# Two-layer transformer: attention, seven-product squared-ReLU MLP, gated layer embeddings

A Trainium2 kernel in Tile, and a series of changes to it. Each change is traced through the code, then its result is given.

For each of `DEPTH` layers the kernel runs an attention mixer, an MLP and a gated embedding step, with the residual kept in `hall`. Each operand of `mm3` is split into a high and a low F32R part, and `mm3` accumulates three matmuls per product in PSUM. The MLP walks four chunks: `up` makes seven slices per tile in `u` and rounds them into `uh` and `ul`, and `down` multiplies them by weights and weight sums; `put` builds the sums in place and `take` splits both into `wh` and `wl` tiles. ScalarE does the copies and activations, VectorE most sums and subtractions, and DMAs load weights and gather partial results in `part_d`. Tile derives the waits from the tile accesses and the slots of each tag, and `order` adds edges that fix the schedule further.

## The inputs

The reference program's inputs, by name, type and shape:

~~~text
x: float32 [1, 512, 1024]
p: float32 [2, 1, 512, 256]
t5_table: float32 [32, 16]
w_in_even: float32 [1, 1024, 3072]
w_out_even: float32 [1, 1024, 1024]
lambda_q1: float32 [1, 64]
lambda_k1: float32 [1, 64]
lambda_q2: float32 [1, 64]
lambda_k2: float32 [1, 64]
subln_g: float32 [1, 128]
w_in_odd: float32 [1, 1024, 3072]
w_out_odd: float32 [1, 1024, 1024]
norm_mix_g: float32 [2, 1024]
norm_mlp_g: float32 [2, 1024]
w_mlp_up: float32 [2, 1024, 4096]
w_mlp_down: float32 [2, 4096, 1024]
norm_ple_g: float32 [2, 1024]
w_ple_gate: float32 [2, 1024, 1024]
w_ple_proj: float32 [2, 256, 1024]
final_norm_g: float32 [1024]
~~~

## The kernel

This version passes the check below. Parts that the changes do not touch are left out, as marked.

~~~python
import math
from contextlib import ExitStack
from itertools import chain
import numpy as np
import concourse.bass as bass
import concourse.tile as tile
from concourse import mybir
from concourse.masks import make_identity
from concourse._compat import with_exitstack
F32 = mybir.dt.float32
F32R = mybir.dt.float32r
I32 = mybir.dt.int32
AF = mybir.ActivationFunctionType
ALU = mybir.AluOpType
AX = mybir.AxisListType
P = 128
D = 1024
S = 512
KT = D // P
QT = S // P
HD = 64
FF = 4 * D
PLE = 256
DEPTH = 2
NORM_EPS = 1e-6
SUBLN_EPS = 1e-5
LAMBDA_INIT = 0.8 - 0.6 * math.exp(-0.3 * 0)
BIG = 1e30
UL = 640
LOAD = (3, 1)
SHIFT = 96
COMBINE = ((0,), (1,), (2, 3), ())
WARM = 10
PVLAG = 2
GROUPS = ((2, 3, 0, 1), (0, 1, 2, 3))
SEVEN = {(1, 0), (1, 1), (1, 2), (2, 0), (2, 1), (2, 2), (3, 0), (3, 1)}
def _bucket(dist):
    n = np.maximum(dist, 0)
    nf = np.maximum(n, 1).astype(np.float32)
    large = 16 + (np.log(nf / np.float32(16)) / np.float32(math.log(8.0)) * np.float32(16)).astype(np.int32)
    return np.where(n < 16, n, np.minimum(large, 31))
# ... lines 42 to 61 left out
):
    nc = tc.nc
    uid = [0]
    def nm(s):
        uid[0] += 1
        return f"{s}_{uid[0]}"
    cpool = ctx.enter_context(tc.tile_pool(name="cpool", bufs=1))
    dpool = ctx.enter_context(tc.tile_pool(name="dpool", bufs=1, space=bass.MemoryType.DRAM))
    wpool = ctx.enter_context(tc.tile_pool(name="wpool", bufs=2))
    apool = ctx.enter_context(tc.tile_pool(name="apool", bufs=8))
    spool = ctx.enter_context(tc.tile_pool(name="spool", bufs=8))
    psum = ctx.enter_context(tc.tile_pool(name="psum", bufs=2, space=bass.MemoryType.PSUM))
    def const(shape, name, dtype=F32):
        return cpool.tile(shape, dtype, tag=name, name=name)
    T_BUFS = {"rs0": 1, "rs1": 1, "e": 5, "tmp": 1, "tmp2": 3}
    mix = []
    def t2k(tag, pool=None, dtype=F32):
        return (pool or (mix[0] if tag in ("tmp", "tmp2") else spool)).tile([P, S], dtype, tag=tag, name=nm(tag), bufs=T_BUFS.get(tag, 2))
    def col(name="c"):
        return mix[1].tile([P, 6], F32, tag="col", name=nm(name), bufs=10)
    PS_BUFS = {"mm": 2, "sc": 2, "tp": 2, "pv": 2}
    def ps(tag):
        return psum.tile([P, S], F32, tag=tag, name=nm(tag), bufs=PS_BUFS[tag])
    wide = ["mm", "mm", "sc", "sc", "tp", "tp", "pv", "pv"]
    wide_i = [0]
    def ps_wide():
        t = ps(wide[wide_i[0] % 8])
        wide_i[0] += 1
        return t
    lo_eng = [nc.gpsimd]
    def wload(src):
        raw = wpool.tile([P, src.shape[-1]], F32, tag="raw", name=nm("raw"), bufs=2)
        load[:] = [nc.sync.dma_start(raw, src).ins]
        return raw
    load = []
    def wsplit(raw, i, nk, n, pool=None):
        bufs = 4
        hi = (pool or wpool).tile([P, nk, n], F32R, tag="wh", name=nm("wh"), bufs=bufs)
        lo = (pool or wpool).tile([P, nk, n], F32R, tag="wl", name=nm("wl"), bufs=bufs)
# ... lines 101 to 111 left out
    def block(src, nk, n):
        raw = wload(src)
        return [wsplit(raw, i, nk, n) for i in range(src.shape[-1] // (nk * n))]
    warm_end = []
    def mm3(acc, lh, ll, rh, rl, start, stop, again=False):
        mm = nc.tensor.matmul(acc, lh, rh, start=start, stop=False, skip_group_check=again)
        if warm_end:
            order(mm.ins, warm_end.pop())
        nc.tensor.matmul(acc, lh, rl, start=False, stop=False, skip_group_check=again)
        return mm.ins, nc.tensor.matmul(acc, ll, rh, start=False, stop=stop, skip_group_check=again).ins
    def lin(acc, wh, wl, ahl, k0, nk, start=True, stop=True):
        for k in range(nk):
            ah, al = ahl[k0 + k]
            mm3(acc, wh[:, k], wl[:, k], ah, al, start and k == 0, stop and k == nk - 1)
    def lin_units(accs, ws, ahl, k0, nk, outer):
        pairs = [(i, k) for k in range(nk) for i in range(len(accs))] if outer else \
            [(i, k) for i in range(len(accs)) for k in range(nk)]
        for i, k in pairs:
            ah, al = ahl[k0 + k]
            mm3(accs[i], ws[i][0][:, k], ws[i][1][:, k], ah, al, k == 0, k == nk - 1)
            yield 2.0
    def run(units):
        for _ in units:
            pass
    LEAD = 8.0
    def interleave(units, total, steps):
        spent, at = -LEAD, 0
        for cost in units:
            spent += cost
            while at < len(steps) and at * (total - LEAD) < spent * len(steps):
                steps[at]()
                at += 1
        for step in steps[at:]:
            step()
    last_split, last_lo = [], []
    def split_tile(src, scale=None, bufs=8, behind=()):
        hi = apool.tile([P, S], F32R, tag="hi", name=nm("hi"), bufs=bufs)
        lo = apool.tile([P, S], F32R, tag="lo", name=nm("lo"), bufs=bufs)
        if scale is None:
            a = nc.scalar.activation(hi, src, AF.Copy)
            b = nc.vector.tensor_tensor(lo, src, hi.bitcast(F32), op=ALU.subtract)
            for later, earlier in zip((a, b), behind):
                order(later.ins, earlier)
        else:
            last_split[:] = [nc.scalar.activation(hi, src, AF.Copy, scale=scale).ins]
            last_lo[:] = [nc.vector.scalar_tensor_tensor(lo, src, scale, hi.bitcast(F32), op0=ALU.mult, op1=ALU.subtract).ins]
        return hi, lo
# ... lines 159 to 168 left out
    nc.vector.memset(eps_s, SUBLN_EPS)
    def rsqrt(y, t, mean, eps, eps_t, scale=1.0, tables=None):
        ln = nc.scalar.activation(y, mean, AF.Ln, bias=eps_t, scale=scale)
        if tables is not None:
            order(ln.ins, tables)
        ex = nc.scalar.activation(y, y, AF.Exp, scale=-0.5)
        nc.vector.tensor_tensor(t, y, y, op=ALU.mult)
        nc.vector.scalar_tensor_tensor(t, mean, eps / scale, t, op0=ALU.add, op1=ALU.mult)
        root[:] = [ex.ins, nc.vector.scalar_tensor_tensor(y, t, 3.0 / scale, y, op0=ALU.subtract, op1=ALU.mult).ins]
    root = []
    def use_tables(after):
        ins = nc.scalar.preload_act_table_set("natural_log_exp_and_others").ins
        for a in after:
            order(ins, a)
        return ins
    def order(later, earlier):
        tc.add_manual_dep(
            later, earlier.name,
            mybir.DependencyInfo(mybir.DependencyClass.NoSync, mybir.DependencyReason.DATA),
            reason="activation tables")
    late_add, gate = [], []
    class Norm:
        def __init__(self, kind, layer):
            self.kind, self.layer, self.hl, self.acc, self.adds = kind, layer, {}, None, []
        def done(self, k, stats=True, dma=None, defer=None):
            self.hl[k] = split_tile(h[k], gcol(self.kind, self.layer, k))
            if stats:
                self.stats(k, dma=dma, defer=defer)
        def stats(self, k, after=(), dma=None, defer=None):
            sq = dma if dma is not None and self.acc is not None else t2k("e" if self.acc else f"rs{(self.kind + self.layer) % 2}")
            act = nc.scalar.activation(sq, h[k], AF.Square)
# ... lines 200 to 210 left out
            else:
                add = nc.vector.tensor_tensor(self.acc, self.acc, sq, op=ALU.add)
                self.adds.append(add.ins)
                for a in late_add:
                    order(add.ins, a)
        def finish(self, tables=None, tag="tp"):
            mp = ps(tag)
            hi, lo = t2k("e", dtype=F32R), t2k("e", dtype=F32R)
            nc.scalar.activation(hi, self.acc, AF.Copy)
            nc.vector.tensor_tensor(lo, self.acc, hi.bitcast(F32), op=ALU.subtract)
            nc.tensor.matmul(mp, ones_r, hi, start=True, stop=False)
            nc.tensor.matmul(mp, ones_r, lo, start=False, stop=True)
            rsqrt(self.acc, t2k("e"), mp, NORM_EPS, eps_n, tables=tables)
            return self.acc
        def parts(self):
            return [self.hl[k] for k in range(KT)]
    def newton(y, x, t):
        nc.vector.tensor_tensor(t, y, y, op=ALU.mult)
        nc.vector.scalar_tensor_tensor(t, t, -0.5, x, op0=ALU.mult, op1=ALU.mult)
        nc.vector.scalar_tensor_tensor(y, t, 1.5, y, op0=ALU.add, op1=ALU.mult)
    def rsqrt_cols(dst, x, t):
        nc.vector.tensor_scalar(dst.bitcast(I32), x.bitcast(I32), 1, None, op0=ALU.arith_shift_right)
        nc.vector.tensor_scalar(
            dst.bitcast(I32), dst.bitcast(I32), -1, 0x5F3759DF, op0=ALU.mult, op1=ALU.add)
        for _ in range(3):
            newton(dst, x, t)
    def tok_cols(rstd):
        rp = ps("tp")
        for t in range(QT):
            nc.tensor.transpose(rp[:, t * P:(t + 1) * P], rstd[:, t * P:(t + 1) * P], ident)
        rc = mix[1].tile([P, QT], F32, tag="rcol", name=nm("rcol"), bufs=2)
        nc.vector.tensor_scalar(rc, rp.rearrange("p (t c) -> p t c", c=P)[:, :, 0], -0.5, None, op0=ALU.mult)
        return rc
    hall = const([P, KT, S], "h")
    h = [hall[:, k] for k in range(KT)]
    def gcol(kind, layer, k):
        j = 16 * kind + 8 * layer + k
        return gcols[:, j:j + 1]
# ... lines 249 to 256 left out
    raw0 = wpool.tile([P, 2 * KT * P], F32, tag="raw", name=nm("raw"), bufs=2)
    raw0v = raw0.rearrange("p (i k c) -> p i k c", i=2, k=KT)
    src0 = w_in[0, 0].rearrange("p (i k c) -> p i k c", i=2, k=KT)
    blk0 = [tuple(wpool.tile([P, KT, P], F32R, tag=t, name=nm(t), bufs=4) for t in ("wh", "wl")) for _ in range(2)]
# ... lines 261 to 273 left out
    urow = dpool.tile([2, 16, UL], F32, tag="urow", name="urow")
    def prepare():
        a, b, c, d = (mix[0].tile([P, S], F32, tag="bias", name=nm("prep"), bufs=4) for _ in range(4))
# ... lines 277 to 299 left out
    pjd = dpool.tile([DEPTH, KT, P, S], F32, tag="pjd", name="pjd")
    def ple_units(layer):
        raw = wpool.tile([P, 2 * KT * P], F32, tag="raw", name=nm("raw"), bufs=2)
# ... lines 303 to 305 left out
        for c in range(2):
            wh, wl = wsplit(raw, c, 2, 512)
            for i in range(4):
# ... lines 309 to 316 left out
                t = mix[0].tile([P, S], F32, tag="bias", name=nm("pjt"), bufs=4) if i % 2 else t2k("tmp2")
# ... lines 318 to 322 left out
    KLB = 2
    kl_i = [0]
    def mixer(layer, norm, nxt):
        st = ExitStack()
        mpool = st.enter_context(tc.tile_pool(name=f"mpool{layer}", bufs=2))
        small = st.enter_context(tc.tile_pool(name=f"small{layer}", bufs=2))
        mix[:] = [mpool, small]
        klz = [[mpool.tile([P, S], F32R, tag=f"klz{s}{x}", name=nm("klz"), bufs=1) for x in range(KLB)]
# ... lines 331 to 334 left out
        NSLOT = 13
        pth = [mpool.tile([P, NSLOT, P], F32R, tag=f"pth{i}", name=nm("pth"), bufs=1) for i in range(2)]
        ptl = [mpool.tile([P, NSLOT, P], F32R, tag=f"ptl{i}", name=nm("ptl"), bufs=1) for i in range(2)]
# ... lines 338 to 340 left out
        keep = [] if layer else [small.tile([P, S + 8], F32, tag=f"keep{x}", name=nm("keep"), bufs=1) for x in range(2)]
        keep_i = [0]
        if keep:
            diag = mpool.tile([P, S], F32, tag="diag", name=nm("diag"), bufs=1)
# ... lines 345 to 350 left out
        def statistics():
            if not layer:
                for k in range(KT):
                    norm.stats(k, last_split)
            stat["rstd"] = norm.finish(use_tables(sig_tail) if layer else None)
        nblk = [0]
        def next_block():
            nblk[0] += 1
            return w_in[layer, nblk[0] - 1]
        first = []
        lead_in = ["sc", "sc", "mm", "mm", "pv", "tp"]
        oT = [mpool.tile([P, S], F32, tag=f"o{k}", name=nm("o"), bufs=1) for k in range(KT)]
        def project(g, cur):
# ... lines 364 to 366 left out
            v = mpool.tile([P, QT, 512], F32R, tag="v", name=nm("v"), bufs=2)
# ... lines 368 to 422 left out
            def evacuate(isq, i, acc, qk, qscale):
# ... lines 424 to 428 left out
                if isq:
                    qq = [mpool.tile([P, S], F32R, tag="qq", name=nm("qq"), bufs=5) for _ in ends]
# ... lines 431 to 437 left out
                khs = [mpool.tile([P, S], F32R, tag="kh", name=nm("kh"), bufs=5) for _ in ends]
                kl_i[0] += 1
                def copies(which):
                    for s in which:
                        a, b = ends[s]
                        nc.scalar.activation(khs[s][a], f[a], AF.Copy)
                        nc.scalar.activation(khs[s][b], f[a], AF.Copy)
                    for s in which:
                        a = ends[s][0]
                        nc.vector.tensor_tensor(kls[s][a], f[a], khs[s][a].bitcast(F32), op=ALU.subtract)
# ... lines 448 to 461 left out
        def scores(hd, i):
            q, kh, kl = hd
            n = max(256, P * (i + 1))
            sp = ps("sc")
            qs = slice(i * P, (i + 1) * P)
            nc.tensor.matmul(sp[:, 0:n], q[:, qs], kh[:, 0:n], start=True, stop=False)
            nc.tensor.matmul(sp[:, 0:n], q[:, qs], kl[:, 0:n], start=False, stop=True)
            return sp
        def load_bias(slot):
            bt = mpool.tile([P, S], F32, tag="bias", name=nm("bias"), bufs=4)
            src = bass.AP(tensor=urow.tensor, offset=urow.offset + (layer * 16 + slot) * UL + 1, ap=[[1, P], [1, S]])
            nc.sync.dma_start(bt, src)
            return bt
        def soft(hd, bt, i, mn, s):
            n = P * (i + 1)
            sp = scores(hd, i)
            e = t2k("e")
            nc.vector.tensor_tensor_reduce(
                e[:, 0:n], sp[:, 0:n], bt[:, 0:n][:, ::-1], op0=ALU.add, op1=ALU.min,
                scale=1.0, scalar=3e38, accum_out=mn)
            nc.scalar.activation(e[:, 0:n], e[:, 0:n], AF.Exp, scale=-1.0, bias=mn, accum_out=s)
            return e
        def transpose(e, i):
            tp = ps("tp")
            for j in range(i + 1):
                nc.tensor.transpose(tp[:, j * P:(j + 1) * P], e[:, j * P:(j + 1) * P], ident)
            return tp
        def transposed(tp, i, pt):
            n = P * (i + 1)
            src = tp[:, 0:n].rearrange("p (j c) -> p j c", c=P)
            dh = pth[pt][:, i:i + 3 * i + 1:3, :]
            dl = ptl[pt][:, i:i + 3 * i + 1:3, :]
            a = nc.scalar.activation(dh, src, AF.Copy)
            evicts[:] = [a.ins, nc.vector.tensor_tensor(dl, src, dh.bitcast(F32), op=ALU.subtract).ins]
# ... lines 496 to 507 left out
        def attend(g, kind, v, heads):
            LAG = 3
# ... lines 510 to 573 left out
            def subnorm(x):
                o = oT[2 * g + x]
                hi, rs, lo = squares.pop(x)
                mp = ps("pv")
                nc.tensor.matmul(mp, ones_r, hi, start=True, stop=False)
                nc.tensor.matmul(mp, ones_r, lo, start=False, stop=True)
                rsqrt(rs, t2k("tmp2"), mp, SUBLN_EPS, eps_s, scale=float(D // P))
                nc.vector.scalar_tensor_tensor(o, o, gsub, rs, op0=ALU.mult, op1=ALU.mult)
            def step(n):
                m = n - LAG
                evict = lambda: None
                if 0 <= m < QT * nh:
                    tp = transpose(ready.pop(m), m % QT)
                    evict = lambda: transposed(tp, m % QT, pts[m // QT])
                if n < QT * nh:
                    ready[n] = weights(n // QT, n % QT, evict)
                else:
                    evict()
                m = n - LAG - PVLAG
                if m >= 0 and m % QT == QT - 1 and m // QT < nh:
                    combine(m // QT)
                m -= 3
                if kind == "diff" and m >= 0 and m % QT == QT - 1 and m // QT < nh:
                    subnorm(m // QT)
            return [(lambda n=n: step(n)) for n in range(QT * nh + LAG + PVLAG + 3 * (kind == "diff"))]
        groups = GROUPS[layer]
        tiles = [2 * g + d for g in groups for d in range(2)]
        ohl = []
        def spread(units, every):
            for x, cost in enumerate(units):
                if x % every == 0 and len(ohl) < 6:
                    ohl.append(split_tile(oT[tiles[len(ohl)]]))
                yield cost
        def out_first(behind=()):
            for c in range(4):
                blk = block(w_outa[layer, c], 6, P)
                accs = [ps("mm") for _ in range(2)]
                for k, i in [(k, i) for k in range(6) for i in range(2)] if c == 0 else \
                        [(k, i) for i in range(2) for k in range(6)]:
                    if k == len(ohl):
                        ohl.append(split_tile(oT[tiles[k]], behind=behind if k else ()))
                    mm3(accs[i], blk[i][0][:, k], blk[i][1][:, k], *ohl[k], k == 0, k == 5)
                    yield 2.0
                    if k == 5:
                        nc.vector.tensor_tensor(h[2 * c + i], h[2 * c + i], accs[i], op=ALU.add)
        cur = []
        run(project(groups[0], cur))
        for n, g in enumerate(groups[1:]):
            steps = attend(*cur)
            cur = []
            if layer == 0 and n == 2:
                interleave(chain(ple_units(0), project(g, cur)), 132.0, steps)
            else:
# ... lines 627 to 632 left out
        for c, (wh, wl) in enumerate(block(w_outb[layer], 2, 512)):
            for i in range(4):
                acc = ps_wide()
                cs = slice(i * P, (i + 1) * P)
                lin(acc, wh[:, :, cs], wl[:, :, cs], ohl, 6, 2)
                nc.vector.tensor_tensor(h[4 * c + i], h[4 * c + i], acc, op=ALU.add)
                nxt.done(4 * c + i)
        st.close()
    HW = S // 2
    T1, B11, T3, B21, B22, T2, T4 = range(7)
    A22, A11, A21, A12 = range(4)
    part_d = dpool.tile([DEPTH, QT, P, D], F32, tag="part", name="part")
    def mlp(layer, fpool, norm, nxt):
        ahl = norm.parts()
        rstd, hidden, combos, nat, low, high = [], {}, [], [], [], []
        NCH = 4
        def quarter(dtype=F32):
            return fpool.tile([P, 2, S], dtype, tag="q", name=nm("q"), bufs=3)
        def differences(u):
            nc.vector.tensor_tensor(u[:, 0], u[:, 0], u[:, 1], op=ALU.subtract)
            nc.vector.tensor_tensor(u[:, 1], u[:, 3], u[:, 1], op=ALU.subtract)
            nc.vector.scalar_tensor_tensor(u[:, 3], u[:, 0], -1.0, u[:, 3], op0=ALU.mult, op1=ALU.subtract)
            nc.vector.scalar_tensor_tensor(u[:, 2], u[:, 3], -1.0, u[:, 2], op0=ALU.mult, op1=ALU.subtract)
        def combine_inputs(m):
            u = quarter().rearrange("p a c -> p (a c)").rearrange("p (a c) -> p a c", a=4)
            for j in range(2):
                k = 2 * m + j
                nc.scalar.activation(
                    u[:, 2 * j:2 * j + 2].rearrange("p a c -> p (a c)"), h[k], AF.Copy, scale=gcol(1, layer, k))
            differences(u)
            hi, lo = (fpool.tile([P, SHIFT * (not m and t == "th") + 4 * HW], F32R, tag=f"{t}{m}", name=nm(t), bufs=1)[:, -4 * HW:]
                      .rearrange("p (a c) -> p a c", a=4) for t in ("th", "tl"))
            nc.scalar.activation(hi, u, AF.Copy)
            nc.vector.tensor_tensor(lo, u, hi.bitcast(F32), op=ALU.subtract)
            (h0, l0), (h1, l1) = ahl[2 * m], ahl[2 * m + 1]
            left, right = slice(0, HW), slice(HW, S)
            combos.append({T1: (hi[:, 0], lo[:, 0]), T3: (hi[:, 1], lo[:, 1]), T4: (hi[:, 2], lo[:, 2]), T2: (hi[:, 3], lo[:, 3]),
                           B11: (h0[:, left], l0[:, left]), B21: (h1[:, left], l1[:, left]), B22: (h1[:, right], l1[:, right])})
        def split(src, pair=None):
            hi, lo = pair or [wpool.tile([P, 2, S], F32R, tag=t, name=nm(t), bufs=4) for t in ("wh", "wl")]
            high[:] = [nc.scalar.activation(hi, src, AF.Copy).ins]
            low[:] = [nc.vector.tensor_tensor(lo, src, hi.bitcast(F32), op=ALU.subtract).ins]
            return hi, lo
        def up_products(ch, c, u):
            rv = wload(w_up[layer, 4 * ch + c]).rearrange("p (s c) -> p s c", s=4)
            s13, s24, one = quarter(), quarter(), quarter(F32R)
            nc.vector.tensor_tensor(s13, rv[:, A22:A11 + 1], rv[:, A21:A21 + 1].to_broadcast([P, 2, S]), op=ALU.add)
            nc.vector.tensor_tensor(s24[:, 0], s13[:, 0], rv[:, A11], op=ALU.add)
            nc.vector.tensor_tensor(s24[:, 1], s24[:, 0], rv[:, A12], op=ALU.add)
            w41 = split(rv[:, A22:A11 + 1])
            w2 = split(rv[:, A12:A12 + 1], (one[:, 0:1], one[:, 1:2]))
            for a in last_snap:
                order(high[0], a)
            last_snap.clear()
            w24 = split(s24)
            for a in snapped:
                order(high[0], a)
            w13 = split(s13)
            run0, first, second = (ps_wide()[:, 0:HW] for _ in range(3))
            snaps = [t2k(f"rs{layer % 2}"), t2k("e")]
            def product(acc, w, x, t, start, stop):
                for k in range(4):
                    cols = slice(k * P, k * P + P)
                    mm3(acc, w[0][:, x, cols], w[1][:, x, cols], *combos[k][t], start and k == 0, stop and k == 3, again=not start)
            def snap(x, acc):
                t = snaps[x // 2][:, (x % 2) * HW:(x % 2) * HW + HW]
                snapped[:] = [nc.scalar.activation(t, acc, AF.Copy).ins]
                return t
            left, right = rstd[0][:, 0:HW], rstd[0][:, HW:S]
            product(run0, w41, 1, B11, True, True)
            s1 = snap(0, run0)
            product(first, w2, 0, B21, True, True)
            product(run0, w24, 0, T2, False, True)
            s2 = snap(1, run0)
            nc.vector.tensor_tensor(u[:, B11], first, s1, op=ALU.add)
            product(second, w13, 0, T1, True, True)
            r5 = snap(2, second)
            while rounds:
                rounds.pop()()
            product(run0, w13, 1, T3, False, True)
            s3 = snap(3, run0)
            product(second, w24, 1, B22, False, True)
            nc.vector.tensor_tensor(u[:, B22], s3, r5, op=ALU.add)
            nc.vector.scalar_tensor_tensor(u[:, B22], u[:, B22], 0.0, right, op0=ALU.min, op1=ALU.mult)
            nc.vector.tensor_tensor(u[:, T3], second, s2, op=ALU.add)
            top, bottom = (u[:, x:x + 2].rearrange("p a c -> p (a c)") for x in (B11, B21))
            chain = [nc.vector.scalar_tensor_tensor(top, top, 0.0, rstd[0], op0=ALU.max, op1=ALU.mult).ins]
            chain.append(nc.scalar.activation(top, top, AF.Square, scale=0.5).ins)
            product(run0, w41, 0, T4, False, True)
            chain.append(nc.vector.scalar_tensor_tensor(u[:, B21], run0, 0.0, left, op0=ALU.min, op1=ALU.mult).ins)
            chain.append(nc.scalar.activation(bottom, bottom, AF.Square, scale=0.5).ins)
            return chain
        def up(ch, c):
            if (ch, c) not in SEVEN:
                blk = block(w_up[layer, 4 * ch + c], KT, P)
                accs = [ps_wide() for _ in range(2)]
                run(lin_units(accs, blk, ahl, 0, KT, ch == 0 and c == 0))
                if not rstd:
                    rstd.append(norm.finish(use_tables(sig_tail) if layer == 0 else None))
            uh, ul = (fpool.tile([P, 7, HW], F32R, tag=t, name=nm(t), bufs=4) for t in ("uh", "ul"))
            u = fpool.tile([P, 7, HW], F32, tag="u", name=nm("u"), bufs=1)
            if (ch, c) in SEVEN:
                chain = up_products(ch, c, u)
            else:
                chain = []
                for i, acc in enumerate(accs):
                    ui = u[:, B11 + 2 * i:B11 + 2 * i + 2].rearrange("p a c -> p (a c)")
                    chain.append(nc.vector.scalar_tensor_tensor(ui, acc, 0.0, rstd[0], op0=ALU.max, op1=ALU.mult).ins)
                    chain.append(nc.scalar.activation(ui, ui, AF.Square, scale=0.5).ins)
            nc.vector.tensor_tensor(
                u[:, T1:T3 + 1:2], u[:, B11:B22 + 1:3], u[:, T3:T3 + 1].to_broadcast([P, 2, HW]), op=ALU.subtract)
            nc.vector.scalar_tensor_tensor(
                u[:, T2], u[:, T1], -1.0, u[:, B22], op0=ALU.mult, op1=ALU.subtract)
            t4 = nc.vector.scalar_tensor_tensor(
                u[:, T4], u[:, T2], -1.0, u[:, B21], op0=ALU.mult, op1=ALU.subtract)
            def round(x):
                nc.scalar.activation(uh[:, x], u[:, x], AF.Copy)
                return nc.vector.tensor_tensor(ul[:, x], u[:, x], uh[:, x].bitcast(F32), op=ALU.subtract)
            if (ch, c) in SEVEN and (ch, c + 1) in SEVEN:
                part = round(slice(0, 3))
                rounds.append(lambda: round(slice(3, 7)))
            else:
                for x in (slice(0, 3), slice(3, 7)) if (ch, c) == (0, 3) else (slice(0, 7),):
                    part = round(x)
            hidden[ch, c] = (uh, ul, part.ins, chain[0], chain[3], t4.ins)
        def load_parts():
            for t in range(QT):
                x = fpool.tile([P, D], F32, tag=f"tl{t}", name=nm("nat"), bufs=1)
                order(nc.sync.dma_start(x, part_d[layer, t]).ins, load[0])
                nat.append(x)
        def add_state(t):
            for i in range(2):
                tp = ps_wide()
                for k in range(4):
                    nc.tensor.transpose(tp[:, k * P:k * P + P], h[4 * i + k][:, t * P:t * P + P], ident)
                x = nat[t][:, i * S:i * S + S]
                nc.vector.tensor_tensor(x, x, tp, op=ALU.add)
        def turn(i, t, banks):
            for k in range(4):
                x, y = (t, k) if layer < DEPTH - 1 else (k, t)
                nc.tensor.transpose(banks[x][:, y * P:y * P + P], nat[t][:, i * S + k * P:i * S + k * P + P], ident)
            if layer < DEPTH - 1:
                to = hall[:, 4 * i:4 * i + 4, t * P:t * P + P]
                nc.vector.tensor_tensor(to, to, banks[t].rearrange("p (k c) -> p k c", k=4), op=ALU.add)
        def turned(i, banks):
            for k in range(4):
                if layer < DEPTH - 1:
                    nxt.done(4 * i + k)
                else:
                    nxt.hl[4 * i + k] = split_tile(banks[k], gcol(2, layer, 4 * i + k))
        def squares(i, t):
            nc.scalar.activation(t2k("e"), nat[t][:, i * S:i * S + S], AF.Square, accum_out=ssq[0][:, i, t:t + 1])
        rounds = []
        ssq, last_snap, snapped = [], [], []
        def down(ch):
            first, last = ch == 0, ch == NCH - 1
            src = w_down[layer, ch].rearrange("p (b s a c) -> p b s a c", b=2, s=4, a=2)
            raws = [wpool.tile([P, 2 * KT * P], F32, tag="raw", name=nm("raw"), bufs=2).rearrange("p (s a c) -> p s a c", s=2, a=2)
                    for _ in range(2)]
            wts = [{A22: raws[0][:, 0], A21: raws[0][:, 1], A11: raws[1][:, 0], A12: raws[1][:, 1]},
                   {a: quarter() for a in (A11, A22, A21)}]
            def fetch(b, a):
                load[:] = [nc.sync.dma_start(wts[b][a], src[:, b, a]).ins]
            for b in range(2):
                for a in (A22, A21, A11):
                    fetch(b, a)
            fetch(0, A12)
            parts, banks = {}, {}
            adding = {} if first else dict(accum_op=ALU.add)
            def take(b, a, key):
                parts[key, b] = split(wts[b][a])
            def put(b, a, c):
                return nc.vector.tensor_tensor(wts[b][a], wts[b][a], wts[b][c], op=ALU.add).ins
            def product(key, b, t, bank, tag=None, rows=False):
                start = bank not in banks
                if start:
                    banks[bank] = [ps(tag) if last else ps_wide() for _ in range(2)]
                wh, wl = parts[key, b]
                pairs = [(m, x) for x in range(2) for m in range(2)] if rows else [(m, x) for m in range(2) for x in range(2)]
                for m, x in pairs:
                    uh, ul = hidden[ch, 2 * b + m][:2]
                    tk = slice(x * P, x * P + P)
                    mm3(banks[bank][x], uh[:, t, tk], ul[:, t, tk], wh[:, m], wl[:, m], start and m == 0, b == 1 and m == 1,
                        again=key in "637")
            def collect(bank, i, js, sign, add=True):
                for x in range(2):
                    e = t2k("e")
                    nc.scalar.activation(e, banks[bank][x], AF.Copy, scale=sign)
                    for j in js:
                        to = nat[2 * j + x][:, i * S:i * S + S] if last else part_d[layer, 2 * j + x, :, i * S:i * S + S]
                        (nc.gpsimd if add else nc.sync).dma_start(to, e, **(dict(accum_op=ALU.add) if add else {}))
            def settle(bank, i, js, op=ALU.add):
                for j in js:
                    for x in range(2):
                        to = nat[2 * j + x][:, i * S:i * S + S]
                        nc.vector.tensor_tensor(to, to, banks[bank][x], op=op)
                        if layer == DEPTH - 1:
                            squares(i, 2 * j + x)
            after = hidden[ch, 3][2]
            take(0, A22, "4")
            take(0, A11, "1")
            put(0, A22, A21)
            take(0, A22, "5")
            if first:
                take(0, A12, "2")
            take(1, A11, "1")
            take(1, A22, "4")
            product("4", 0, T4, "4", "mm")
            product("1", 0, B11, "0", "tp")
            product("5", 0, T1, "2", "sc")
            if first:
                product("2", 0, B21, "1", "mm")
            s2a = put(0, A22, A11)
            if first:
                order(s2a, hidden[ch, 3][5])
            take(0, A22, "6")
            product("1", 1, B11, "0")
            collect("0", 0, (0,), 1.0, ch > 0)
            order(put(1, A22, A21), after)
            take(1, A22, "5")
            if first:
                after = low[0]
            product("4", 1, T4, "4")
            if last:
                settle("4", 1, (0,), ALU.subtract)
            s2b = put(1, A22, A11)
            if not first:
                take(0, A12, "2")
            take(1, A22, "6")
            product("6", 0, T2, "0")
            order(put(1, A21, A11), s2b if first else low[0])
            wts[1][A12] = quarter()
            fetch(1, A12)
            order(put(0, A21, A11), s2b if first else after)
            product("5", 1, T1, "2")
            if last:
                settle("2", 1, (1,), ALU.subtract)
            product("6", 1, T2, "0")
            if first or last:
                collect("0", 0, (1,), 1.0, last)
            else:
                held = fpool.tile([P, 7, HW], F32, tag="u", name=nm("held"), bufs=1)[:, 0:4].rearrange("p (x a) c -> p x (a c)", x=2)
                for x in range(2):
                    nc.scalar.activation(held[:, x], banks["0"][x], AF.Copy)
            take(0, A21, "7")
            if not first:
                product("2", 0, B21, "1", "mm")
            take(1, A21, "7")
            product("7", 0, T3, "0")
            take(1, A12, "2")
            product("7", 1, T3, "0")
            if last:
                settle("0", 1, (0, 1), ALU.subtract)
            else:
                u3 = [t2k("e") for _ in range(2)]
                for e, acc in zip(u3, banks["0"]):
                    last_snap[:] = [nc.scalar.activation(e, acc, AF.Copy).ins]
                for j, bank in ((1, "2"), (0, "4")):
                    for x in range(2):
                        e = t2k("e") if j else u3[x]
                        nc.vector.scalar_tensor_tensor(e, banks[bank][x], -1.0, u3[x], op0=ALU.mult, op1=ALU.subtract)
                        (nc.sync if first else nc.gpsimd).dma_start(part_d[layer, 2 * j + x, :, S:D], e, **adding)
            s4a = put(0, A22, A12)
            if not first:
                order(s4a, s2b)
            take(0, A22, "3")
            product("2", 1, B21, "1")
            if last:
                settle("1", 0, (0,))
                right = [ps(t) for t in ("pv", "pv", "tp", "tp")]
                for t in range(2):
                    turn(1, t, right)
            else:
                collect("1", 0, (0,), 1.0)
            put(1, A22, A12)
            take(1, A22, "3")
            product("3", 0, B22, "2")
            if last:
                for t in range(2, QT):
# ... lines 912 to 914 left out
                n = (4, 256) if layer < DEPTH - 1 else (2, S)
                gate.append(wsplit(raw, 0, *n))
                gate.append(wsplit(raw, 1, *n))
            product("3", 1, B22, "2", rows=last)
            if first:
                collect("2", 0, (1,), 1.0)
            elif not last:
                for x in range(2):
                    e = t2k("e")
                    nc.vector.tensor_tensor(e, held[:, x], banks["2"][x], op=ALU.add)
                    nc.gpsimd.dma_start(part_d[layer, 2 + x, :, 0:S], e, accum_op=ALU.add)
            if not last:
                return
            left = [ps(t) for t in (("mm", "mm", "pv", "pv") if layer < DEPTH - 1 else ("mm", "mm", "pv", "pv"))]
            for t in range(2):
                turn(0, t, left)
            def rest():
                settle("2", 0, (1,))
                for t in range(2, QT):
                    turn(0, t, left)
                turned(0, left)
            return rest
        for ch in range(NCH):
            for c in range(4):
                up(ch, c)
                if ch == 0:
                    for m in COMBINE[c]:
                        combine_inputs(m)
                if (ch, c) == LOAD:
                    load_parts()
                if layer == DEPTH - 1 and ch == NCH - 1 and c in (1, 2):
                    for t in range(2):
                        add_state(2 * c - 2 + t)
            if ch == NCH - 1:
                pj = []
                for x in range(4):
                    t = fpool.tile([P, 2, S], F32, tag=f"th{x}", name=nm("pj"), bufs=1)
                    for y in range(2):
                        pj.append(t[:, y])
                if layer == DEPTH - 1:
                    gb = fpool.tile([P, 7, HW], F32, tag="u", name=nm("gb"), bufs=1).rearrange("p a c -> p (a c)")[:, 0:D]
                    ssq.append(fpool.tile([P, 2, QT], F32, tag="ssqn", name=nm("ssqn"), bufs=1))
            rest = down(ch)
        for x, t in enumerate(pj):
            nc.sync.dma_start(t, pjd[layer, x])
# ... lines 960 to 962 left out
        nc.sync.dma_start(gb, bass.AP(tensor=final_norm_g.tensor, offset=final_norm_g.offset, ap=[[0, P], [1, D]]))
        return pj, rest, quarter, nat, gb, ssq[0]
    def ple_t(layer, norm, nxt, pj, rest, quarter):
        ahl = norm.hl
        accs = [[ps(t) for _ in range(2)] for t in ("tp", "sc")]
        def contract(c, half, blk):
            wh, wl = blk
            for i, acc in enumerate(accs[c]):
                for k in range(4):
                    ah, al = ahl[4 - 4 * half + k]
                    cols = slice(i * P, i * P + P)
                    mm3(acc, wh[:, k, cols], wl[:, k, cols], ah, al, half == 0 and k == 0, half == 1 and k == 3)
        def close(c, rstd):
            for i, acc in enumerate(accs[c]):
                k = 2 * c + i
                gt = quarter()[:, 0]
                nc.vector.tensor_tensor(gt, acc, rstd, op=ALU.mult)
                sg = nc.scalar.activation(gt, gt, AF.Sigmoid, scale=-0.5)
                sig_tail[:] = [sg.ins]
                nc.vector.tensor_tensor(gt, gt, pj[k], op=ALU.mult)
                nc.vector.tensor_tensor(h[k], h[k], gt, op=ALU.add)
                nxt.done(k)
# ... lines 985 to 994 left out
        for c in range(2, 4):
            accs.append([ps("pv" if c == 2 else "mm") for _ in range(2)])
            raw = wload(w_gate[layer, c])
            for half in range(2):
                contract(c, half, wsplit(raw, half, 4, 256))
            if c == 3:
                close(2, rstd)
                ahead.append(block(w_in[layer + 1, 0], KT, P))
                close(3, rstd)
    def ple_final(layer, fpool, norm, pj, rest, quarter, hk, gb, ssqn):
        ahl = norm.hl
        ssq = [fpool.tile([P, 3], F32, tag=f"ssq{t}", name=nm("ssq"), bufs=1) for t in range(QT)]
# ... lines 1007 to 1016 left out
        def spare(src):
            hi, lo = (fpool.tile([P, 7, HW], F32R, tag=t, name=nm(t), bufs=4)[:, 0:4].rearrange("p a c -> p (a c)")
                      .rearrange("p (a c) -> p a c", a=2) for t in ("uh", "ul"))
            src = src.rearrange("p (a c) -> p a c", a=2)
            nc.scalar.activation(hi, src, AF.Copy)
            nc.vector.tensor_tensor(lo, src, hi.bitcast(F32), op=ALU.subtract)
            return hi, lo
        tags = iter(["tp", "tp", "sc", "sc", "mm", "mm", "pv", "pv", "tp"])
        rcol = []
        for c in range(2):
# ... lines 1027 to 1033 left out
            def contract(t, b, i):
                tk = slice(t * P, (t + 1) * P)
                c0, n = parts[t][i]
                wh, wl = gw[b]
                for k in range(2):
                    ah, al = ahl[(2 * b + k + 4) % KT]
                    mm3(accs[t][i][:, 0:n], ah[:, tk], al[:, tk], wh[:, k, c0:c0 + n], wl[:, k, c0:c0 + n],
                        b == 0 and k == 0, b == 3 and k == 1)
            if c == 0:
# ... lines 1043 to 1047 left out
                mean, rc, w = (fpool.tile([P, QT], F32, tag=f"rc{x}", name=nm("rc"), bufs=1) for x in range(3))
# ... lines 1049 to 1051 left out
            for t in range(QT):
# ... lines 1053 to 1073 left out
                m, r, w = (fpool.tile([P, 1], F32, tag="fin", name=nm("fin"), bufs=6) for _ in range(3))
# ... lines 1075 to 1089 left out
    for layer in range(DEPTH):
# ... lines 1091 to 1093 left out
        with tc.tile_pool(name=f"fpool{layer}", bufs=1) as fpool:
# ... lines 1095 to 1101 left out
def _pack(w, rows, c0, n, subs, split_rows=False):
    t = np.stack([w[r * P:(r + 1) * P, c0:c0 + n] for r in rows], axis=1)
    if split_rows:
        t = t.reshape(P, subs, len(rows) // subs, n)
    else:
        t = t.reshape(P, len(rows), subs, n // subs).transpose(0, 2, 1, 3)
    return t.reshape(P, -1)
def _pack4(w, r0, c0):
    t = w[r0 * P:(r0 + 8) * P, c0:c0 + 2 * P].reshape(4, 2, P, 2, P)
    return np.stack([t[:, j, :, i].transpose(1, 0, 2) for i, j in ((1, 1), (0, 0), (1, 0), (0, 1))], axis=1).reshape(P, -1)
def _pack_down(w, r0):
    t = w[r0 * P:(r0 + 8) * P].reshape(2, 2, 2, P, 2, S)
    return np.stack([t[:, :, j, :, i].transpose(2, 0, 1, 3) for i, j in ((1, 1), (0, 0), (1, 0), (0, 1))], axis=2).reshape(P, -1)
# ... lines 1115 to 1159 left out
_OUTS = [((1, S, D), "float32")]
def kernel(**inputs):
# ... lines 1162 to 1166 left out
    for name, a in _feeds({n: np.asarray(v) for n, v in inputs.items()}).items():
        arrays[f"in_{name}_dram"] = a
        args.append(nc.dram_tensor(f"in_{name}_dram", a.shape, mybir.dt.from_np(a.dtype), kind="ExternalInput").ap())
    for i, (shape, dtype) in enumerate(_OUTS):
        dt = mybir.dt.from_np(np.dtype(dtype))
        args.append(nc.dram_tensor(f"out_{i}_dram", shape, dt, kind="ExternalOutput").ap())
# ... lines 1173 to 1177 left out
~~~

## The check

Each version is built for the chip and then run in the instruction-level simulator with its race detector on. The run must end, and the outputs must be finite and agree with the reference within bounds. A version can fail by a data race (a PSUM bank conflict among them), a semaphore race, a deadlock, NaN or inf, wrong values, a read of memory that it has not written, or a refusal by the build. The simulator fills memory that was never written with NaN and refuses most reads of bytes that still belong to an earlier tile. Tile gives a tile its slot at its first write; tiles of one tag take their slots in the order in which the code first writes them, while other ready work may be reordered; a deadlock over slots is found when the kernel is built.

## Change 1, to the kernel above

~~~diff
--- before.py
+++ after.py
@@ -689,7 +689,7 @@
                 order(high[0], a)
             w13 = split(s13)
             run0, first, second = (ps_wide()[:, 0:HW] for _ in range(3))
-            snaps = [t2k(f"rs{layer % 2}"), t2k("e")]
+            snaps = [t2k(f"rs{layer % 2}"), one[:, 1].bitcast(F32)]
             def product(acc, w, x, t, start, stop):
                 for k in range(4):
                     cols = slice(k * P, k * P + P)
@@ -814,10 +814,12 @@
                     tk = slice(x * P, x * P + P)
                     mm3(banks[bank][x], uh[:, t, tk], ul[:, t, tk], wh[:, m], wl[:, m], start and m == 0, b == 1 and m == 1,
                         again=key in "637")
-            def collect(bank, i, js, sign, add=True):
+            def collect(bank, i, js, sign, add=True, behind=None):
                 for x in range(2):
                     e = t2k("e")
-                    nc.scalar.activation(e, banks[bank][x], AF.Copy, scale=sign)
+                    a = nc.scalar.activation(e, banks[bank][x], AF.Copy, scale=sign)
+                    if behind is not None:
+                        order(a.ins, behind)
                     for j in js:
                         to = nat[2 * j + x][:, i * S:i * S + S] if last else part_d[layer, 2 * j + x, :, i * S:i * S + S]
                         (nc.gpsimd if add else nc.sync).dma_start(to, e, **(dict(accum_op=ALU.add) if add else {}))
@@ -847,23 +849,25 @@
                 order(s2a, hidden[ch, 3][5])
             take(0, A22, "6")
             product("1", 1, B11, "0")
-            collect("0", 0, (0,), 1.0, ch > 0)
             order(put(1, A22, A21), after)
+            low6 = low[0]
             take(1, A22, "5")
+            collect("0", 0, (0,), 1.0, ch > 0, high[0])
             if first:
                 after = low[0]
             product("4", 1, T4, "4")
             if last:
                 settle("4", 1, (0,), ALU.subtract)
             s2b = put(1, A22, A11)
+            order(low6, s2b)
             if not first:
                 take(0, A12, "2")
             take(1, A22, "6")
             product("6", 0, T2, "0")
-            order(put(1, A21, A11), s2b if first else low[0])
+            order(put(1, A21, A11), s2b)
             wts[1][A12] = quarter()
             fetch(1, A12)
-            order(put(0, A21, A11), s2b if first else after)
+            order(put(0, A21, A11), after)
             product("5", 1, T1, "2")
             if last:
                 settle("2", 1, (1,), ALU.subtract)
@@ -893,8 +897,7 @@
                         nc.vector.scalar_tensor_tensor(e, banks[bank][x], -1.0, u3[x], op0=ALU.mult, op1=ALU.subtract)
                         (nc.sync if first else nc.gpsimd).dma_start(part_d[layer, 2 * j + x, :, S:D], e, **adding)
             s4a = put(0, A22, A12)
-            if not first:
-                order(s4a, s2b)
+            order(s4a, s2b)
             take(0, A22, "3")
             product("2", 1, B21, "1")
             if last:
~~~

The change places the second snapshot buffer of `up_products` in `one[:, 1]`, moves the first `collect` in `down` behind a split, and re-aims several `order` edges, one making `low6` follow `s2b`. Two things are to be checked: whether `r5` and `s3` overwrite `one[:, 1]` only after the matmuls reading `w2`, and whether the edge from `s2b` to `low6` agrees with the `wl` slot order.

`w2 = split(rv[:, A12:A12 + 1], (one[:, 0:1], one[:, 1:2]))` puts the low part of `w2` in `one[:, 1]`, and the third matmul of each of the four `mm3` calls in `product(first, w2, 0, B21, True, True)` reads it. `r5` and `s3` stand later in the code, so Tile makes both writes wait for those matmuls. That order holds.

In `down(0)` key "6" writes the seventh `wl` tile and `take(1, A22, "5")` the eighth. `s2b` overwrites `wts[1][A22]`, so it waits for the eighth tile's subtract, which reads it. That subtract gets no slot before the seventh tile is first written, and `order(low6, s2b)` holds the seventh behind `s2b`. The circle is closed. `s2b` also reads `wts[1][A11]`, so the three `q` slots stay held and `fetch(1, A12)` never starts.

Verdict: it deadlocks.

Result: the version deadlocked.

~~~text
DeadlockException: Deadlock detected!
Tile pj_938_5502 (needed by I-5857, InstDMACopy from kernel.py::962) is waiting for a slot of tag 'th0' of pool 'fpool0' (bufs=1); all of that tag's slots are held by th_557_3031.
Tile pj_939_5503 (needed by I-5859, InstDMACopy from kernel.py::962) is waiting for a slot of tag 'th1' of pool 'fpool0' (bufs=1); all of that tag's slots are held by th_570_3114.
Tile pj_940_5504 (needed by I-5861, InstDMACopy from kernel.py::962) is waiting for a slot of tag 'th2' of pool 'fpool0' (bufs=1); all of that tag's slots are held by th_583_3197.
Tile pj_941_5505 (needed by I-5863, InstDMACopy from kernel.py::962) is waiting for a slot of tag 'th3' of pool 'fpool0' (bufs=1); all of that tag's slots are held by th_586_3208.
[cut]
~~~

## Change 2, to the kernel above

~~~diff
--- before.py
+++ after.py
@@ -707,8 +707,6 @@
             nc.vector.tensor_tensor(u[:, B11], first, s1, op=ALU.add)
             product(second, w13, 0, T1, True, True)
             r5 = snap(2, second)
-            while rounds:
-                rounds.pop()()
             product(run0, w13, 1, T3, False, True)
             s3 = snap(3, run0)
             product(second, w24, 1, B22, False, True)
~~~

The change deletes the loop in `up_products` that pops and calls the closures stored in `rounds`. Two things are to be checked: whether slices 3 to 6 of every `uh` and `ul` are written before `product` in `down` reads them, and whether each `u` tile, held in a single buffer, has all its readers issued before the next `u` takes the slot.

Where (ch, c) and (ch, c + 1) are both in `SEVEN`, `up` runs only `part = round(slice(0, 3))` and leaves slices 3 to 6 to the closure in `rounds`. With the loop gone nothing calls it, so for (1, 0), (1, 1), (2, 0), (2, 1) and (3, 0) the slices `B21`, `B22`, `T2` and `T4` stay unwritten. In `down(1)`, `product("4", 0, T4, "4", "mm")` starts with `hidden[1, 0]` and reads slice 6 of its `uh`. That is the fifth `uh` tile on four slots. The first slot freed is that of `hidden[0, 0]`, finished in `m == 0` of `product("3", 0, B22, "2")`. Slice 6 therefore still belongs to the tile of (0, 0).

The readers of `u` that remain all stand inside its own `up` call, before the next tile's first write, so its single slot passes on safely. The first place decides: the matmul reads bytes of an earlier tile, and a chip would multiply the stale `T4` of chunk 0.

Verdict: it reads memory that it has not written, or goes out of bounds.

Result: the version read memory that it had not written, or went out of bounds.

~~~text
RuntimeError: Attempt to read data for sbuf tensor uh_652_3578 (id: 460) accessed memory that's potentially conflicting with
  - uh_553_3012 (line 730, id: 375)
~~~

## Change 3, to the kernel above

~~~diff
--- before.py
+++ after.py
@@ -685,8 +685,6 @@
                 order(high[0], a)
             last_snap.clear()
             w24 = split(s24)
-            for a in snapped:
-                order(high[0], a)
             w13 = split(s13)
             run0, first, second = (ps_wide()[:, 0:HW] for _ in range(3))
             snaps = [t2k(f"rs{layer % 2}"), t2k("e")]
@@ -696,7 +694,7 @@
                     mm3(acc, w[0][:, x, cols], w[1][:, x, cols], *combos[k][t], start and k == 0, stop and k == 3, again=not start)
             def snap(x, acc):
                 t = snaps[x // 2][:, (x % 2) * HW:(x % 2) * HW + HW]
-                snapped[:] = [nc.scalar.activation(t, acc, AF.Copy).ins]
+                nc.scalar.activation(t, acc, AF.Copy)
                 return t
             left, right = rstd[0][:, 0:HW], rstd[0][:, HW:S]
             product(run0, w41, 1, B11, True, True)
@@ -783,7 +781,7 @@
         def squares(i, t):
             nc.scalar.activation(t2k("e"), nat[t][:, i * S:i * S + S], AF.Square, accum_out=ssq[0][:, i, t:t + 1])
         rounds = []
-        ssq, last_snap, snapped = [], [], []
+        ssq, last_snap = [], []
         def down(ch):
             first, last = ch == 0, ch == NCH - 1
             src = w_down[layer, ch].rearrange("p (b s a c) -> p b s a c", b=2, s=4, a=2)
@@ -860,10 +858,10 @@
                 take(0, A12, "2")
             take(1, A22, "6")
             product("6", 0, T2, "0")
-            order(put(1, A21, A11), s2b if first else low[0])
+            order(put(1, A21, A11), after if first else s2b)
             wts[1][A12] = quarter()
             fetch(1, A12)
-            order(put(0, A21, A11), s2b if first else after)
+            order(put(0, A21, A11), after)
             product("5", 1, T1, "2")
             if last:
                 settle("2", 1, (1,), ALU.subtract)
~~~

The change drops the `snapped` list with its edges onto the split of `s24`, and gives the two `A21` updates in `down` different predecessors. Two things are to be checked: whether the splits of `s24` and `s13` can obtain `wh` and `wl` slots without blocking the preceding `snap` calls, and whether `wts[1][A12]` takes its `quarter` slot only after the last read of the previous tile.

Each `up_products` call splits three pairs into `wh` and `wl`: `w41`, `w24` and `w13`. With four slots, the next call's `w24` needs one release and its `w13` two. Old `w13` is freed by `product(run0, w13, 1, T3, False, True)` and old `w24` by `product(second, w24, 1, B22, False, True)`. The first waits for `s2`, the second for `r5`, and neither for `s3`. The old `snap` calls read only PSUM and write `rs` and `e` tiles. The Trainium skill's TensorE page gives ScalarE a strict FIFO queue, so a split ahead of `s3` delays it but needs nothing from it. No snapshot is blocked.

`wts[1]` holds three `quarter()` tiles on three `q` slots. Its `A11` tile is read by `take(1, A11, "1")`, `s2b` and `put(1, A21, A11)`, and Tile releases it after all three, so `fetch(1, A12)` comes after the last read. The new predecessors `after` and `s2b` stand earlier in the code and use neither the new tile nor a result of the two puts.

Verdict: it passes the check.

Result: the version passed the check.

## Change 4, to the kernel above

~~~diff
--- before.py
+++ after.py
@@ -745,15 +745,9 @@
                 u[:, T2], u[:, T1], -1.0, u[:, B22], op0=ALU.mult, op1=ALU.subtract)
             t4 = nc.vector.scalar_tensor_tensor(
                 u[:, T4], u[:, T2], -1.0, u[:, B21], op0=ALU.mult, op1=ALU.subtract)
-            def round(x):
+            for x in (slice(0, 3), slice(3, 7)) if (ch, c) == (0, 3) else (slice(0, 7),):
                 nc.scalar.activation(uh[:, x], u[:, x], AF.Copy)
-                return nc.vector.tensor_tensor(ul[:, x], u[:, x], uh[:, x].bitcast(F32), op=ALU.subtract)
-            if (ch, c) in SEVEN and (ch, c + 1) in SEVEN:
-                part = round(slice(0, 3))
-                rounds.append(lambda: round(slice(3, 7)))
-            else:
-                for x in (slice(0, 3), slice(3, 7)) if (ch, c) == (0, 3) else (slice(0, 7),):
-                    part = round(x)
+                part = nc.vector.tensor_tensor(ul[:, x], u[:, x], uh[:, x].bitcast(F32), op=ALU.subtract)
             hidden[ch, c] = (uh, ul, part.ins, chain[0], chain[3], t4.ins)
         def load_parts():
             for t in range(QT):
@@ -860,10 +854,10 @@
                 take(0, A12, "2")
             take(1, A22, "6")
             product("6", 0, T2, "0")
-            order(put(1, A21, A11), s2b if first else low[0])
+            order(put(1, A21, A11), s2b)
             wts[1][A12] = quarter()
             fetch(1, A12)
-            order(put(0, A21, A11), s2b if first else after)
+            order(put(0, A21, A11), after)
             product("5", 1, T1, "2")
             if last:
                 settle("2", 1, (1,), ALU.subtract)
~~~

The change rounds `u` into `uh` and `ul` at the end of each `up` call instead of deferring part through `rounds`, and changes the predecessors of two `put` calls in `down`. Two things are to be checked: whether all seven slices of `uh` and `ul` are written from the right `u`, and whether the new predecessors `s2b` and `after` leave the vector instructions without a cycle.

Both branches of `up` fill slices 1 to 4 of `u`. Then `u[:, T1:T3 + 1:2]` writes slices 0 and 2, and the two following instructions write `T2` and `T4`, slices 5 and 6. The new loop rounds `slice(0, 7)`, or `slice(0, 3)` and `slice(3, 7)` for (0, 3), so seven slices reach `uh` and `ul` from the same call's `u`. Its single slot goes to the next `u` only after these readers, all earlier in the code. `rounds` stays empty, so `while rounds` runs zero times, and `hidden[ch, 3][2]` is still the last subtract.

`s2b` reads `wts[1][A22]` and `wts[1][A11]`, while `put(1, A21, A11)` writes `wts[1][A21]`; `s2b` needs nothing from it. `after` is the subtract for key "5" of half 1 in the first chunk, and `hidden[ch, 3][2]` in the others. Neither reads `wts[0][A21]`, which the second put writes. Both edges run from a later instruction to an earlier one, as do the data waits, so these edges and data waits form no circle among themselves.

Verdict: it passes the check.

Result: the version passed the check.

## Change 5, to the kernel above

~~~diff
--- before.py
+++ after.py
@@ -814,10 +814,12 @@
                     tk = slice(x * P, x * P + P)
                     mm3(banks[bank][x], uh[:, t, tk], ul[:, t, tk], wh[:, m], wl[:, m], start and m == 0, b == 1 and m == 1,
                         again=key in "637")
-            def collect(bank, i, js, sign, add=True):
+            def collect(bank, i, js, sign, add=True, behind=None):
                 for x in range(2):
                     e = t2k("e")
-                    nc.scalar.activation(e, banks[bank][x], AF.Copy, scale=sign)
+                    a = nc.scalar.activation(e, banks[bank][x], AF.Copy, scale=sign)
+                    if behind is not None:
+                        order(a.ins, behind)
                     for j in js:
                         to = nat[2 * j + x][:, i * S:i * S + S] if last else part_d[layer, 2 * j + x, :, i * S:i * S + S]
                         (nc.gpsimd if add else nc.sync).dma_start(to, e, **(dict(accum_op=ALU.add) if add else {}))
@@ -847,23 +849,25 @@
                 order(s2a, hidden[ch, 3][5])
             take(0, A22, "6")
             product("1", 1, B11, "0")
-            collect("0", 0, (0,), 1.0, ch > 0)
             order(put(1, A22, A21), after)
+            low6 = low[0]
             take(1, A22, "5")
+            collect("0", 0, (0,), 1.0, ch > 0, high[0])
             if first:
                 after = low[0]
             product("4", 1, T4, "4")
             if last:
                 settle("4", 1, (0,), ALU.subtract)
             s2b = put(1, A22, A11)
+            order(low6, s2b)
             if not first:
                 take(0, A12, "2")
             take(1, A22, "6")
             product("6", 0, T2, "0")
-            order(put(1, A21, A11), s2b if first else low[0])
+            order(put(1, A21, A11), s2b)
             wts[1][A12] = quarter()
             fetch(1, A12)
-            order(put(0, A21, A11), s2b if first else after)
+            order(put(0, A21, A11), after)
             product("5", 1, T1, "2")
             if last:
                 settle("2", 1, (1,), ALU.subtract)
@@ -893,8 +897,7 @@
                         nc.vector.scalar_tensor_tensor(e, banks[bank][x], -1.0, u3[x], op0=ALU.mult, op1=ALU.subtract)
                         (nc.sync if first else nc.gpsimd).dma_start(part_d[layer, 2 * j + x, :, S:D], e, **adding)
             s4a = put(0, A22, A12)
-            if not first:
-                order(s4a, s2b)
+            order(s4a, s2b)
             take(0, A22, "3")
             product("2", 1, B21, "1")
             if last:
~~~

The change moves the first `collect` in `down` behind the split for key "5", adds an edge making `low6` follow `s2b`, and alters the predecessors of other `put` calls. Two things are to be checked: whether `collect` reads `banks["0"]` before key "6" accumulates there, and whether `low6` can wait for `s2b` given the order in which `wl` tiles are first written.

`product("1", 0, B11, "0", "tp")` and `product("1", 1, B11, "0")` fill `banks["0"]`. `collect` now follows `take(1, A22, "5")`, with `high[0]` naming that split's ScalarE copy, and `product("6", 0, T2, "0")` still stands further down. Tile makes that matmul wait for the two copies in `collect`, so they read key "1" alone. This place holds.

With `first` true the splits run "4", "1", "5", "2" for half 0, "1", "4" for half 1, then "6" for half 0 and "5" for half 1. `low6` therefore writes `wl` tile 7 and the subtract for "5" tile 8. Tile 8 gets none of the four slots before tile 7 is first written. `order(low6, s2b)` puts tile 7 behind `s2b`. `s2b = put(1, A22, A11)` overwrites `wts[1][A22]`, which the subtract of tile 8 has yet to read. The three wait in a ring. `wts[1][A11]` keeps its unserved reader `s2b`, no `q` slot of the three is freed, and `fetch(1, A12)` cannot begin.

Verdict: it deadlocks.

Result: the version deadlocked.

~~~text
DeadlockException: Deadlock detected!
Tile pj_946_5510 (needed by I-5865, InstDMACopy from kernel.py::962) is waiting for a slot of tag 'th0' of pool 'fpool0' (bufs=1); all of that tag's slots are held by th_557_3031.
Tile pj_947_5511 (needed by I-5867, InstDMACopy from kernel.py::962) is waiting for a slot of tag 'th1' of pool 'fpool0' (bufs=1); all of that tag's slots are held by th_570_3114.
Tile pj_948_5512 (needed by I-5869, InstDMACopy from kernel.py::962) is waiting for a slot of tag 'th2' of pool 'fpool0' (bufs=1); all of that tag's slots are held by th_583_3197.
Tile pj_949_5513 (needed by I-5871, InstDMACopy from kernel.py::962) is waiting for a slot of tag 'th3' of pool 'fpool0' (bufs=1); all of that tag's slots are held by th_586_3208.
[cut]
~~~

## Change 6, on top of change 4

~~~diff
--- before.py
+++ after.py
@@ -689,13 +689,14 @@
                 order(high[0], a)
             w13 = split(s13)
             run0, first, second = (ps_wide()[:, 0:HW] for _ in range(3))
-            snaps = [t2k(f"rs{layer % 2}"), t2k("e")]
+            halves = t2k(f"rs{layer % 2}")
+            snaps = [halves[:, 0:HW], halves[:, HW:S], u[:, B22], halves[:, 0:HW]]
             def product(acc, w, x, t, start, stop):
                 for k in range(4):
                     cols = slice(k * P, k * P + P)
                     mm3(acc, w[0][:, x, cols], w[1][:, x, cols], *combos[k][t], start and k == 0, stop and k == 3, again=not start)
             def snap(x, acc):
-                t = snaps[x // 2][:, (x % 2) * HW:(x % 2) * HW + HW]
+                t = snaps[x]
                 snapped[:] = [nc.scalar.activation(t, acc, AF.Copy).ins]
                 return t
             left, right = rstd[0][:, 0:HW], rstd[0][:, HW:S]
@@ -707,8 +708,6 @@
             nc.vector.tensor_tensor(u[:, B11], first, s1, op=ALU.add)
             product(second, w13, 0, T1, True, True)
             r5 = snap(2, second)
-            while rounds:
-                rounds.pop()()
             product(run0, w13, 1, T3, False, True)
             s3 = snap(3, run0)
             product(second, w24, 1, B22, False, True)
@@ -776,7 +775,6 @@
                     nxt.hl[4 * i + k] = split_tile(banks[k], gcol(2, layer, 4 * i + k))
         def squares(i, t):
             nc.scalar.activation(t2k("e"), nat[t][:, i * S:i * S + S], AF.Square, accum_out=ssq[0][:, i, t:t + 1])
-        rounds = []
         ssq, last_snap, snapped = [], [], []
         def down(ch):
             first, last = ch == 0, ch == NCH - 1
@@ -854,10 +852,10 @@
                 take(0, A12, "2")
             take(1, A22, "6")
             product("6", 0, T2, "0")
-            order(put(1, A21, A11), s2b)
+            order(put(1, A21, A11), s2b if first else low[0])
             wts[1][A12] = quarter()
             fetch(1, A12)
-            order(put(0, A21, A11), after)
+            order(put(0, A21, A11), s2b if first else after)
             product("5", 1, T1, "2")
             if last:
                 settle("2", 1, (1,), ALU.subtract)
~~~

The change keeps the snapshots in one `halves` tile plus `u[:, B22]`, reusing the first half for `s3`, removes the leftover `rounds` code, and alters two predecessors in `down`. Two things are to be checked: whether `s1` has been read before `s3` overwrites it, and whether `r5` stays intact in `u[:, B22]`, within a slot already released by the earlier `u` tile, until its sum.

`snap(0, run0)` fills `halves[:, 0:HW]`, and `nc.vector.tensor_tensor(u[:, B11], first, s1, op=ALU.add)` is the only reader of `s1`. `s3 = snap(3, run0)` writes the same 256 columns after that add in the code, so Tile holds the ScalarE write until VectorE has read them. `s2` lies in the other half and stays until the sum into `u[:, T3]`. The first place holds.

The version it starts from rounds all seven slices at the end of each `up`, so the removed loop had nothing to pop. All readers of the old `u` precede the first write of the new one, `u[:, B11]`, and the single slot passes on without a circle. `r5` sits in slice 4; before its sum only slice 1 is written. That sum reads `s3` and `r5` and writes back to the addresses of `r5`, element by element. `product(second, w24, 1, B22, False, True)` waits until `r5` has been copied out. In `down` the two edges again point to earlier instructions, `s2b`, `low[0]` or `after`.

Verdict: it passes the check.

Result: the version passed the check.

## Change 7, on top of change 4

~~~diff
--- before.py
+++ after.py
@@ -685,8 +685,6 @@
                 order(high[0], a)
             last_snap.clear()
             w24 = split(s24)
-            for a in snapped:
-                order(high[0], a)
             w13 = split(s13)
             run0, first, second = (ps_wide()[:, 0:HW] for _ in range(3))
             snaps = [t2k(f"rs{layer % 2}"), t2k("e")]
@@ -696,7 +694,7 @@
                     mm3(acc, w[0][:, x, cols], w[1][:, x, cols], *combos[k][t], start and k == 0, stop and k == 3, again=not start)
             def snap(x, acc):
                 t = snaps[x // 2][:, (x % 2) * HW:(x % 2) * HW + HW]
-                snapped[:] = [nc.scalar.activation(t, acc, AF.Copy).ins]
+                nc.scalar.activation(t, acc, AF.Copy)
                 return t
             left, right = rstd[0][:, 0:HW], rstd[0][:, HW:S]
             product(run0, w41, 1, B11, True, True)
@@ -707,8 +705,6 @@
             nc.vector.tensor_tensor(u[:, B11], first, s1, op=ALU.add)
             product(second, w13, 0, T1, True, True)
             r5 = snap(2, second)
-            while rounds:
-                rounds.pop()()
             product(run0, w13, 1, T3, False, True)
             s3 = snap(3, run0)
             product(second, w24, 1, B22, False, True)
@@ -776,8 +772,7 @@
                     nxt.hl[4 * i + k] = split_tile(banks[k], gcol(2, layer, 4 * i + k))
         def squares(i, t):
             nc.scalar.activation(t2k("e"), nat[t][:, i * S:i * S + S], AF.Square, accum_out=ssq[0][:, i, t:t + 1])
-        rounds = []
-        ssq, last_snap, snapped = [], [], []
+        ssq, last_snap = [], []
         def down(ch):
             first, last = ch == 0, ch == NCH - 1
             src = w_down[layer, ch].rearrange("p (b s a c) -> p b s a c", b=2, s=4, a=2)
@@ -808,10 +803,12 @@
                     tk = slice(x * P, x * P + P)
                     mm3(banks[bank][x], uh[:, t, tk], ul[:, t, tk], wh[:, m], wl[:, m], start and m == 0, b == 1 and m == 1,
                         again=key in "637")
-            def collect(bank, i, js, sign, add=True):
+            def collect(bank, i, js, sign, add=True, behind=None):
                 for x in range(2):
                     e = t2k("e")
-                    nc.scalar.activation(e, banks[bank][x], AF.Copy, scale=sign)
+                    a = nc.scalar.activation(e, banks[bank][x], AF.Copy, scale=sign)
+                    if behind is not None:
+                        order(a.ins, behind)
                     for j in js:
                         to = nat[2 * j + x][:, i * S:i * S + S] if last else part_d[layer, 2 * j + x, :, i * S:i * S + S]
                         (nc.gpsimd if add else nc.sync).dma_start(to, e, **(dict(accum_op=ALU.add) if add else {}))
@@ -841,15 +838,18 @@
                 order(s2a, hidden[ch, 3][5])
             take(0, A22, "6")
             product("1", 1, B11, "0")
-            collect("0", 0, (0,), 1.0, ch > 0)
             order(put(1, A22, A21), after)
+            low6 = low[0]
             take(1, A22, "5")
+            collect("0", 0, (0,), 1.0, ch > 0, high[0])
             if first:
                 after = low[0]
             product("4", 1, T4, "4")
             if last:
                 settle("4", 1, (0,), ALU.subtract)
             s2b = put(1, A22, A11)
+            take(0, A22, "6")
+            order(low[0], s2b)
             if not first:
                 take(0, A12, "2")
             take(1, A22, "6")
@@ -887,8 +887,7 @@
                         nc.vector.scalar_tensor_tensor(e, banks[bank][x], -1.0, u3[x], op0=ALU.mult, op1=ALU.subtract)
                         (nc.sync if first else nc.gpsimd).dma_start(part_d[layer, 2 * j + x, :, S:D], e, **adding)
             s4a = put(0, A22, A12)
-            if not first:
-                order(s4a, s2b)
+            order(s4a, s2b)
             take(0, A22, "3")
             product("2", 1, B21, "1")
             if last:
~~~

The change removes `snapped` and `rounds`, moves the first `collect` in `down` behind a split, repeats the split for key "6" after `s2b`, and orders `s4a` behind `s2b` always. Two things are to be checked: whether the repeated `take(0, A22, "6")` reads the same `wts[0][A22]` values as the first, and whether the extra `wh` and `wl` tiles get slots without a cycle.

`s2a = put(0, A22, A11)` is the last write to `wts[0][A22]` before the first `take(0, A22, "6")`. Between the two takes the puts write `wts[1][A22]` only, and the next write, `s4a`, waits for the reads of both splits. Each copy holds the same sum of `A22`, `A21` and `A11`, and `parts["6", 0]` names the second.

In `down(0)` the first copy is `wl` tile 7, "5" of half 1 is tile 8 and the second copy tile 9. No matmul reads tile 7, so its slot is free after its own split. Tile 9 needs five releases: half 0 of "4", "1", "5" and "2" gives four and tile 7 the fifth. Later chunks split "2" afterwards, so these are tiles 6, 7 and 8, and four releases suffice. `order(low[0], s2b)` makes tile 9 follow `s2b`, `s2b` follows tile 8's reads of `wts[1][A22]`, and tile 8 follows tile 7: a chain. `collect` waits for tile 8's copy, whose slot no `collect` frees. Removing `snapped` only drops edges.

Verdict: it passes the check.

Result: the version passed the check.

## Change 8, on top of change 7

~~~diff
--- before.py
+++ after.py
@@ -848,8 +848,7 @@
             if last:
                 settle("4", 1, (0,), ALU.subtract)
             s2b = put(1, A22, A11)
-            take(0, A22, "6")
-            order(low[0], s2b)
+            order(low6, s2b)
             if not first:
                 take(0, A12, "2")
             take(1, A22, "6")
@@ -887,7 +886,8 @@
                         nc.vector.scalar_tensor_tensor(e, banks[bank][x], -1.0, u3[x], op0=ALU.mult, op1=ALU.subtract)
                         (nc.sync if first else nc.gpsimd).dma_start(part_d[layer, 2 * j + x, :, S:D], e, **adding)
             s4a = put(0, A22, A12)
-            order(s4a, s2b)
+            if not first:
+                order(s4a, s2b)
             take(0, A22, "3")
             product("2", 1, B21, "1")
             if last:
~~~

The change removes the second `take(0, A22, "6")`, orders the original split's `low6` behind `s2b`, and orders `s4a` behind `s2b` only when `first` is false. Two things are to be checked: whether `low6` can wait for `s2b` while the later split for key "5" takes its `wl` slot in code order, and whether `s4a` updates `wts[0][A22]` only after key "6" has been split.

`low6 = low[0]` stands after `take(0, A22, "6")`, so it is the VectorE subtract that first writes the `wl` tile of that split. `take(1, A22, "5")` writes the next one. In `down(0)` these are `wl` tiles 7 and 8, on four slots, and tile 8 may be first written only after tile 7. `s2b = put(1, A22, A11)` changes `wts[1][A22]` in place, so it waits for the subtract of tile 8, which reads it. `order(low6, s2b)` adds the last link: tile 7 waits for `s2b`, `s2b` for tile 8, tile 8 for tile 7. A free slot does not open the ring.

`s4a = put(0, A22, A12)` writes `wts[0][A22]`, which `low6` reads, so Tile keeps it behind the split of key "6" with or without the edge to `s2b`. That order is right, but `low6` never issues. `wts[0]` keeps both `raw` slots, so the next chunk's `wload` waits, and `wts[1]` keeps all three `q` slots, so `fetch(1, A12)` waits too.

Verdict: it deadlocks.

Result: the version deadlocked.

~~~text
DeadlockException: Deadlock detected!
Tile pj_946_5500 (needed by I-5855, InstDMACopy from kernel.py::952) is waiting for a slot of tag 'th0' of pool 'fpool0' (bufs=1); all of that tag's slots are held by th_557_3031.
Tile pj_947_5501 (needed by I-5857, InstDMACopy from kernel.py::952) is waiting for a slot of tag 'th1' of pool 'fpool0' (bufs=1); all of that tag's slots are held by th_570_3114.
Tile pj_948_5502 (needed by I-5859, InstDMACopy from kernel.py::952) is waiting for a slot of tag 'th2' of pool 'fpool0' (bufs=1); all of that tag's slots are held by th_583_3197.
Tile pj_949_5503 (needed by I-5861, InstDMACopy from kernel.py::952) is waiting for a slot of tag 'th3' of pool 'fpool0' (bufs=1); all of that tag's slots are held by th_586_3208.
[cut]
~~~
